# A change to a kernel

A Trainium2 kernel in raw Bass. Each change is traced through the code before it is run; then its result is given, and at the end why.

## The inputs

From the reference program:

~~~python
D_MODEL = 1024
BATCH = 1
SEQ = 256
DEPTH = 1
MIX_WIDTH = D_MODEL
FNET_WIDTH = MIX_WIDTH // 2
FNET_GROUPS = 4
FNET_GROUP_DIM = FNET_WIDTH // FNET_GROUPS
HEAD_DIM = 64
N_Q_HEADS = (MIX_WIDTH - FNET_WIDTH) // HEAD_DIM
N_KV_HEADS = 2
GQA_GROUP = N_Q_HEADS // N_KV_HEADS
ATTN_WIDTH = N_Q_HEADS * HEAD_DIM
KV_WIDTH = N_KV_HEADS * HEAD_DIM
IN_WIDTH = FNET_WIDTH + ATTN_WIDTH + 2 * KV_WIDTH
D_FF = 2752
GRID_W = 64
AXIS_DIM = HEAD_DIM // 2
ROPE_THETA = 10000.0
Q_BLOCK = 128
EPS = 1e-6
DEPTH_2 = 2
N_A = DEPTH_2 // 2
N_B = DEPTH_2 - N_A
CONV_W = 3
N_HEADS = 8
HEAD_DIM_2 = D_MODEL // N_HEADS
BLOCK = 256
TOPK = 3
Q_CHUNK = 32
ROT_DIM = HEAD_DIM_2 // 4
ROPE_THETA_2 = 500000.0
MEM_LEN = 256
MEM_HEADS = 4
MEM_HEAD_DIM = D_MODEL // MEM_HEADS
D_FF_2 = ((8 * D_MODEL + 3 * 256 - 1) // (3 * 256)) * 256
_drawn_inputs = setup_inputs
def setup_inputs(seed=0):
    out = dict(first_inputs(seed))
    for name, value in second_inputs(seed + 1).items():
        if name != "x":
            out[name + "_2"] = value
    return out
def setup_inputs(seed=0):
    import zlib
    import numpy as np
    out = dict(_drawn_inputs(seed))
    spreads = {}
    factors = {'fnet_b': 2.73,
     'q_norm': 8.0,
     'k_norm': 8.0,
     'norm_mem_2': 8.0,
     'norm_memkv_2': 8.0,
     'norm_ffn_2': 3.566,
     'norm_final_2': 2.799,
     'kv_norm_2': 8.0}
    for name, (base, spread) in spreads.items():
        noise = np.random.default_rng([zlib.crc32(name.encode()), seed]).standard_normal(out[name].shape)
        drawn = base * np.exp(spread * noise) if base else spread * noise
        out[name] = __import__('jax').numpy.asarray(drawn.astype(out[name].dtype))
    for name, factor in factors.items():
        out[name] = (out[name] * factor).astype(out[name].dtype)
    return out
~~~

## The kernel

This version passes the check below. Parts that the changes do not touch are left out, as marked.

~~~python
from contextlib import ExitStack
import numpy as np
import concourse.bass as bass
from concourse import mybir
F32 = mybir.dt.float32
F32R = mybir.dt.float32r
I32 = mybir.dt.int32
ALU = mybir.AluOpType
ACT = mybir.ActivationFunctionType
AX = mybir.AxisListType
P = 128
S = 256
D = 1024
KB = D // P
KP = KB // 2
NT = S // P
TILE = 16
RING = 3
FF = 22
PEEL = 4
EPS = 1e-6
GQ_DIM, MEM_DIM, MOBA_DIM = 64, 256, 128
GQ_HEADS = 10
# ... lines 24 to 28 left out
STREAM = [
# ... lines 30 to 34 left out
WRITES = ["down0", "w_out", "down1", "conv_out", "mem_o0", "down2", "moba_o", "mem_o1", "down3"]
WRITE = {n: i for i, n in enumerate(WRITES)}
DOWNS = {n: i for i, n in enumerate([w for w in WRITES if w.startswith("down")])}
FIRST, COUNT, ROT = {}, {}, {}
# ... lines 39 to 57 left out
def columns(table):
    at, out = 0, {}
    for name, n in table:
        out[name] = (at, at + n)
        at += n
    return out, at
# ... lines 64 to 73 stand in the diff
UNITS = {"gqa": 8, "mem0": 4, "moba": 8, "mem1": 4}
UNIT0 = {"gqa": 0, "mem0": 8, "moba": 12, "mem1": 20}
SCALE = {"gqa": GQ_DIM ** -0.5, "mem0": MEM_DIM ** -0.5, "moba": MOBA_DIM ** -0.5, "mem1": MEM_DIM ** -0.5}
# ... lines 77 to 85 left out
def program(nc, weights, x_t, mem_t, vectors, consts, fourier, fnet_w, positions, out_t):
    ctx = ExitStack()
    with ctx:
        def sb(name, shape, dt=F32):
            return ctx.enter_context(nc.sbuf_tensor(name, shape, dt))
        def sem(name):
            return ctx.enter_context(nc.semaphore(name))
        raw = [sb(f"raw{i}", [P, TILE, P]) for i in range(RING)]
        w_hi = [sb(f"w_hi{i}", [P, TILE, P], F32R) for i in range(RING)]
        w_lo = [sb(f"w_lo{i}", [P, TILE, P], F32R) for i in range(RING)]
        x = sb("x", [P, KB, S])
        mem = sb("mem", [P, KB, S])
        work = sb("work", [P, KB, S])
        xn_hi = sb("xn_hi", [P, KB, S], F32R)
        xn_lo = sb("xn_lo", [P, KB, S], F32R)
        mn_hi = sb("mn_hi", [P, KB, S], F32R)
        mn_lo = sb("mn_lo", [P, KB, S], F32R)
        h_hi = sb("h_hi", [P, FF, S], F32R)
        h_lo = sb("h_lo", [P, FF, S], F32R)
        q_t = sb("q_t", [P, KB, S])
        k_t = sb("k_t", [P, KB, S])
        v_s = sb("v_s", [P, NT, D])
        vec = sb("vec", [P, NV])
# ... lines 109 to 114 stand in the diff
        r_x = sb("r_x", [P, S])
        r_m = sb("r_m", [P, S])
        diag = sb("diag", [P, NT, P])
        scratch = sb("scratch", [P, 8, S])
        small = sb("small", [P, 2, 4, NT])
# ... lines 120 to 126 stand in the diff
        probs_t = [scratch[:, 4 + 2 * i:6 + 2 * i, :] for i in range(2)]
        conv_s = [scratch[:, 0:2, :], scratch[:, 2:4, :]]
        tap_s = scratch[:, 4:6, :]
        gv_t, gk_t, f_w = q_t[:, 4, :], q_t[:, 5, :], q_t[:, 6:8, :].rearrange("p a (b d) -> p (a b) d", d=P)
# ... lines 131 to 133 left out
        bank = [ctx.enter_context(nc.psum_tensor(f"bank{i}", [P, 2, S], F32)) for i in range(8)]
        rot = bank[0:3]
        stat_bank = bank[3]
        acc = bank[4:8]
        def v(name, i=0):
            if name == "gain2":
                return gain2[:, i:i + 1]
            a = VCOL[name][0] + i
            return vec[:, a:a + 1]
        def c(name):
            a, b = CCOL[name]
# ... lines 145 to 153 stand in the diff
        ones_set, pads_set = sem("ones_set"), sem("pads_set")
        weight_hi, weight_lo = sem("weight_hi"), sem("weight_lo")
        tile_done = sem("tile_done")
        drained = sem("drained")
        acc_done = sem("acc_done")
# ... lines 159 to 165 stand in the diff
        qk_squared, qk_sum, qk_root, qk_spread, qk_normed, qk_rotated, qk_done = (
            sem(n) for n in ("qk_squared", "qk_sum", "qk_root", "qk_spread", "qk_normed", "qk_rotated", "qk_done"))
        v_turned, v_copied = sem("v_turned"), sem("v_copied")
        f_feat, f_feat_copied, f_seq, f_seq_copied, f_out, f_rounded, f_split = (
            sem(n) for n in ("f_feat", "f_feat_copied", "f_seq", "f_seq_copied", "f_out", "f_rounded", "f_split"))
        a_scores, a_max, a_exp, a_probs, a_turned, a_turned_copied, a_out, a_rounded, a_split = (
            sem(n) for n in ("a_scores", "a_max", "a_exp", "a_probs", "a_turned", "a_turned_copied", "a_out",
                             "a_rounded", "a_split"))
        y_whole, y_rounded, y_split = sem("y_whole"), sem("y_rounded"), sem("y_split")
        rope_rotated, rope_done = sem("rope_rotated"), sem("rope_done")
        out_ready, stored = sem("out_ready"), sem("stored")
# ... lines 177 to 179 left out
        def plan(kind):
            units = []
            for n in range(UNITS[kind]):
                if kind == "gqa":
                    b, half = GQ_UNITS[n]
# ... lines 185 to 190 left out
                else:
                    parts = PARTS[kind]
                    units.append(dict(q=[q_t[:, 2 * n + i, :] for i in range(2)],
                                      k=[k_t[:, 2 * n + i, :] for i in range(2)],
                                      v=[v_s[:, :, (2 * n + i) * P:(2 * n + i + 1) * P] for i in range(2)],
                                      rows=slice(0, P), blocks=(2 * n, 2 * n + 2), causal=False,
                                      qk_tile=max(parts.index(p) for p in (("q", n), ("k", n)) if p in parts),
                                      v_tile=parts.index(("v", n))))
            return units
# ... lines 200 to 210 stand in the diff
                for s in range(RING):
                    sp.wait_ge(weight_lo, RING * i + s - RING + 1)
                    sp.dma_start(raw[s][:], weights[RING * i + s]).then_inc(landed[s], 16)
            sp.dma_start(mem[:], mem_t).then_inc(mem_landed, 16)
            for name, dst in (("dft_feature", v_s[:, 0, 256:512]), ("dft_cos", v_s[:, 0, 512:1024]),
                              ("dft_sin", v_s[:, 1, 512:1024])):
                a, b = FCOL[name]
                sp.dma_start(dst, fourier[:, a:b]).then_inc(fourier_landed, 16)
            sp.dma_start(f_w, fnet_w).then_inc(fourier_landed, 16)
            with sp.Fori(4, TILES // RING) as i:
                for s in range(RING):
                    sp.wait_ge(weight_lo, RING * i + s - RING + 1)
                    sp.dma_start(raw[s][:], weights[RING * i + s]).then_inc(landed[s], 16)
            for t in range(TILES // RING * RING, TILES):
                sp.wait_ge(weight_lo, t - RING + 1)
                sp.dma_start(raw[t % RING][:], weights[t]).then_inc(landed[t % RING], 16)
            for b in range(KP):
                sp.wait_ge(out_ready, b + 1)
                sp.dma_start(out_t[:, pair(b), :], work[:, pair(b), :]).then_inc(stored, 16)
            sp.wait_ge(stored, 16 * KP)
# ... lines 231 to 265 stand in the diff
                r = ROT[name] + j
# ... lines 267 to 302 stand in the diff
                        pe.wait_ge(drained, 3 * i + (r0 + PEEL + q - 2))
                        square_tile(3 * i + (t0 + PEEL + q), rot[(r0 + PEEL + q) % 3], xn_hi, xn_lo,
                                    slot=(t0 + PEEL + q) % RING)
            def down(n, early=None, late=None):
                t0 = FIRST[f"down{n}"]
                w = WRITE[f"down{n}"]
                def blocks(slot, row, order, start, stop):
                    for k, m in order:
                        mm = products(acc[m // 2][:, m % 2, :], w_hi[slot][:, k * KB + m, :], w_lo[slot][:, k * KB + m, :],
                                      h_hi[:, row + k, :], h_lo[:, row + k, :], start and k == 0 and m % 2 == 0, stop and k == 1)
                        if stop and k == 1 and m % 2 and m < KB - 1:
                            mm.then_inc(acc_done, 1)
                    mm.then_inc(tile_done, 1)
                by_row = [(k, m) for k in range(2) for m in range(KB)]
                pe.wait_ge(weight_lo, t0 + 1)
                pe.wait_ge(h_split, FF * n + 2)
                if w:
                    pe.wait_ge(written, KP * w)
# ... lines 321 to 323 left out
                with pe.Fori(0, FF // 2 // 3) as i:
                    for q in range(3):
                        pe.wait_ge(weight_lo, 3 * i + (t0 + 2 + q))
# ... lines 327 to 330 left out
                pe.wait_ge(weight_lo, t0 + FF // 2)
                pe.wait_ge(h_split, FF * n + FF)
                blocks((t0 + FF // 2 - 1) % RING, FF - 2, [(k, m) for m in range(KB) for k in range(2)], False, True)
            def residual(name, ready):
                pe.wait_ge(written, KP * WRITE[name])
                for b in range(KP):
                    square_tile(FIRST[name] + b, acc[b], h_hi, h_lo, ready=ready if b == 0 else None)
            def part(kind, j, **more):
                what = PARTS[kind][j][0]
                t, out = FIRST[kind] + j, rotating(kind, j)
                if kind == "moba":
                    src = (h_hi[:, KB:2 * KB, :], h_lo[:, KB:2 * KB, :]) if what == "q" else (xn_hi, xn_lo)
                else:
                    src = (xn_hi, xn_lo) if what == "q" else (mn_hi, mn_lo)
# ... lines 345 to 348 left out
            def attention(kind, after_first=None):
                u0, units = UNIT0[kind], plan(kind)
                def scores(n):
# ... lines 352 to 360 left out
                    for t in range(NT):
                        keys = (t + 1) * P if a["causal"] else S
                        for i, (q, k) in enumerate(zip(a["q"], a["k"])):
                            mm = pe.matmul(acc[u % 2][:, t, 0:keys], q[:, t * P:(t + 1) * P], k[:, 0:keys],
                                           start=i == 0, stop=i == len(a["q"]) - 1)
                    mm.then_inc(a_scores, 1)
# ... lines 367 to 370 left out
                for n, a in enumerate(units):
# ... lines 372 to 377 left out
                    for t in range(NT):
                        for kt in range(t + 1 if a["causal"] else NT):
                            mm = pe.transpose(acc[2][:, kt, t * P:(t + 1) * P], probs[u % 2][:, t, kt * P:(kt + 1) * P],
                                              c("ident"))
                    mm.then_inc(a_turned, 1)
# ... lines 383 to 389 left out
                    for i, val in enumerate(a["v"]):
                        for kt in range(NT):
                            q0 = kt * P if a["causal"] else 0
                            mm = pe.matmul(acc[3][:, i, q0:S], val[:, kt, :], probs_t[u % 2][:, kt, q0:S],
                                           start=kt == 0, stop=kt == NT - 1, skip_group_check=True)
                    mm.then_inc(a_out, 1)
# ... lines 396 to 400 left out
            def head_sums():
                pe.wait_ge(qk_squared, 3)
                for t in range(NT):
                    for b in range(GQ_HEADS // 2):
                        at = GQ_HEADS * t + 2 * b
                        mm = pe.matmul(stat_bank[:, 0, at:at + 2], qk_sq[b][:, t * P:(t + 1) * P], c("head_ones"),
                                       start=True, stop=True)
                mm.then_inc(qk_sum, 1)
            for j in range(5):
                square_tile(FIRST["w_in"] + j, rotating("w_in", j), xn_hi, xn_lo, ready=operand("mix") if j == 0 else None,
                            midway=(None, lambda: spread_factor("mix"), None, None, head_sums)[j])
                if j == 0:
                    sums("mix")
            for n in range(NT):
                mm = pe.transpose(acc[3][:, 0, n * P:(n + 1) * P], gv_t[:, n * P:(n + 1) * P], c("ident"))
            mm.then_inc(v_turned, 1)
            def feature_sums(g):
# ... lines 418 to 420 left out
                for n in range(NT):
                    mm = pe.matmul(rot[0][:, n, :], work[:, g, n * P:(n + 1) * P], dft_feature, start=True, stop=True)
                mm.then_inc(f_feat, 1)
# ... lines 424 to 426 left out
            for h in range(GQ_HEADS):
                b, rows = h // 2, slice(h % 2 * GQ_DIM, (h % 2 + 1) * GQ_DIM)
                for t in range(NT):
                    at = GQ_HEADS * t + h
                    mm = pe.matmul(acc[(b + 1) // 2][rows, (b + 1) % 2, t * P:(t + 1) * P],
                                   root[:, 1, at:at + 1].to_broadcast([P, GQ_DIM]), c("ident"), start=True, stop=True)
                if h in (1, 5, 9):
                    mm.then_inc(qk_spread, 1)
            for g in range(4):
# ... lines 436 to 439 left out
                for n in range(NT):
                    pe.matmul(rot[1][:, 0, :], f_s[:, n, 0:P], dft_cos[:, n, :], start=n == 0, stop=False)
                    mm = pe.matmul(rot[1][:, 0, :], f_s[:, n, P:2 * P], dft_sin[:, n, :], start=False, stop=n == NT - 1)
                mm.then_inc(f_seq, 1)
                if g < 3:
# ... lines 445 to 448 left out
                    dst = stat_bank[:, 0, :] if g == 0 else stat_bank[:]
                    pe.matmul(dst, c("rotate"), qk[g], start=True, stop=True).then_inc(qk_rotated, 1)
# ... lines 451 to 456 left out
            attention("gqa")
            residual("w_out", lambda k: [(f_split, 4)] if k == 0 else [(a_split, UNIT0["gqa"] + 2 * (k - 3))] if k >= 4 else [])
            gate_up(1, "ffn2")
# ... lines 460 to 468 stand in the diff
                for j in range(AHEAD[kind]):
                    part(kind, j, ready=operand(kind) if j == 1 else None,
                         midway=(lambda: spread_factor(kind)) if j == 1 else None) if j else part(kind, j)
                    if j == 0:
                        sums(kind)
# ... lines 474 to 476 left out
            gate_up(2, "ffn0")
            down(2)
            def rotate_group(what, part_t, j):
                g = ROPE[what] + j
                pe.wait_ge(drained, ROT["moba"] + MOBA.index((what, j)) + 1)
# ... lines 482 to 488 stand in the diff
                part("moba", j, ready=operand("kv") if j == 0 else operand("mix1") if j == KP else None,
                     midway=(lambda: spread_factor("mix1")) if j == 1 else None)
                if j == 0:
                    sums("mix1")
                elif j > 1:
                    what, i = MOBA[j - 2]
                    rotate_group(what, k_t if what == "k" else q_t, i)
            rotate_group("q", q_t, KP - 2)
            attention("moba", after_first=lambda: rotate_group("q", q_t, KP - 1))
            residual("moba_o", lambda k: [(a_split, UNIT0["moba"] + k + 1)])
            memory_attention(1)
            gate_up(3, "ffn1")
            down(3)
            sums("final")
            spread_factor("final")
# ... lines 504 to 515 stand in the diff
            def after(t):
                split(t + RING)
            def round_pair(b, src, gain, hi):
# ... lines 519 to 543 stand in the diff
                    split(t + RING, slot, turn)
                    act.wait_ge(drained, j + (r0 + 1))
                    act.activation(gu_s[buf][:, 0, :], gu_s[buf][:, 0, :], ACT.Silu).then_inc(gated, 1)
                    act.wait_ge(whole, j + (FF * n + 1))
                    act.activation(h_hi[:, j, :], gu_s[buf][:, 0, :], ACT.Copy).then_inc(h_rounded, 1)
                for j in range(PEEL):
                    tile(t0 + j, j, j % 3, (t0 + j) % RING, (t0 + j) // RING + 1)
# ... lines 551 to 554 left out
            def down_splits(n):
                t0 = FIRST[f"down{n}"]
# ... lines 557 to 560 left out
            def attention(kind):
                u0, units, scale = UNIT0[kind], plan(kind), SCALE[kind]
# ... lines 563 to 573 left out
                for n, a in enumerate(units):
# ... lines 575 to 582 left out
                    if a["causal"]:
                        act.activation(probs_t[u % 2][:, 0, :], acc[2][:, 0, :], ACT.Copy)
                        act.activation(probs_t[u % 2][:, 1, P:S], acc[2][:, 1, P:S], ACT.Copy).then_inc(a_turned_copied, 1)
                    else:
                        act.activation(probs_t[u % 2], acc[2][:], ACT.Copy).then_inc(a_turned_copied, 1)
# ... lines 588 to 604 stand in the diff
            act.wait_ge(trig_ready, 1)
            act.activation(m_sin[:], scratch[0:32, 6, :], ACT.Sin).then_inc(trig_done, 1)
            act.activation(m_cos[:], scratch[0:32, 7, :], ACT.Sin).then_inc(trig_done, 1)
            down_splits(0)
            stream("down0", "mix_norm", "mix")
            after(FIRST["w_in"] - 1)
            after(FIRST["w_in"])
            for g in range(3):
                act.wait_ge(drained, ROT["w_in"] + g + 1)
                src = gk_t if g == 0 else q_t[:, 2 * g - 2:2 * g, :]
                dst = (work[:, 4, :], work[:, 5:7, :], scratch[:, 6:8, :])[g]
                act.activation(dst, src, ACT.Square).then_inc(qk_squared, 1)
# ... lines 617 to 619 left out
            act.activation(v_s[:, :, 0:P], acc[3][:, 0, :].rearrange("p (t d) -> p t d", t=NT), ACT.Copy).then_inc(v_copied, 1)
            after(FIRST["w_in"] + 3)
            for g in range(4):
# ... lines 623 to 625 left out
                act.activation(probs[g % 2], rot[0][:], ACT.Copy).then_inc(f_feat_copied, 1)
# ... lines 627 to 629 left out
                act.activation(probs_t[g % 2][:, 0, :], rot[1][:, 0, :], ACT.Copy).then_inc(f_seq_copied, 1)
# ... lines 631 to 634 left out
            stream("w_out", "ffn2_norm", "ffn2")
            after(FIRST["gu1"] - 1)
            gate_up(1)
            after(FIRST["down1"])
# ... lines 639 to 645 stand in the diff
                act.wait_ge(y_whole, p + 1)
                act.activation(h_hi[:, pair(p), :], tap_s, ACT.Copy).then_inc(y_rounded, 1)
            stream("conv_out", "norm_mem0", "mem0")
            after(FIRST["mem0"] - 1)
            for j in range(AHEAD["mem0"]):
                after(FIRST["mem0"] + j)
            attention("mem0")
# ... lines 653 to 667 left out
            after(FIRST["mem1"] - 1)
            for j in range(AHEAD["mem1"]):
                after(FIRST["mem1"] + j)
            attention("mem1")
            stream("mem_o1", "norm_ffn1", "ffn1")
            after(FIRST["gu3"] - 1)
# ... lines 674 to 680 stand in the diff
            def link(e):
                links[0] += 1
                e.then_inc(linked, 1)
                dve.wait_ge(linked, links[0])
            def split(t, slot=None):
                if slot is None:
                    if t >= TILES:
                        return
                    slot = t % RING
                dve.wait_ge(weight_hi, t + 1)
                dve.tensor_tensor(w_lo[slot][:], raw[slot][:], w_hi[slot][:].bitcast(F32), ALU.subtract).then_inc(weight_lo, 1)
            def after(t):
                split(t + RING - 1)
# ... lines 694 to 699 left out
            def stream(write, gain, name, scale=1.0):
                for b in range(KP + 1):
                    if b < KP:
                        if write in DOWNS and b < KP - 1:
                            dve.wait_ge(acc_done, (KP - 1) * DOWNS[write] + b + 1)
                        else:
                            dve.wait_ge(tile_done, FIRST[write] + (COUNT[write] if write in DOWNS else b + 1))
                        dve.scalar_tensor_tensor(x[:, pair(b), :], acc[b][:], scale, x[:, pair(b), :],
                                                 ALU.mult, ALU.add).then_inc(written, 1)
                    if b and gain:
                        rest_pair(name, b - 1, x, gain, xn_hi, xn_lo)
                    if write not in DOWNS and b < KP - 1:
                        after(FIRST[write] + b)
            def inverse_root(n, done=None):
                m, y, t = (root[:, i, 0:n] for i in range(3))
                link(dve.tensor_scalar(y.bitcast(I32), m.bitcast(I32), 1, None, ALU.logical_shift_right))
                link(dve.tensor_scalar(y.bitcast(I32), y.bitcast(I32), -1.0, ROOT_GUESS, ALU.mult, ALU.add))
                for step in range(ROOT_STEPS):
                    link(dve.tensor_tensor(t, y, y, ALU.mult))
                    link(dve.scalar_tensor_tensor(t, t, -0.5, m, ALU.mult, ALU.mult))
                    e = dve.scalar_tensor_tensor(y, t, 1.5, y, ALU.add, ALU.mult)
                    if done is not None and step == ROOT_STEPS - 1:
                        e.then_inc(done, 1)
                    else:
                        link(e)
            def on_diagonal(col):
                for t in range(NT):
                    e = dve.tensor_scalar(diag[:, t, :], c("ident"), col[:, t:t + 1], None, ALU.mult)
                e.then_inc(factor, 1)
            def factors(name, col):
                dve.wait_ge(summed, SUM[name] + 1)
                link(dve.tensor_scalar(root[:, 0, 0:NT], stat_bank[:, 0, 0:NT], 1.0 / D, EPS, ALU.mult, ALU.add))
                inverse_root(NT)
# ... lines 733 to 741 stand in the diff
                    dve.wait_ge(tile_done, t + 1)
                    dve.tensor_tensor(gu_s[buf], rot[block_of][:], both(r_x[:]), ALU.mult).then_inc(drained, 1)
                def multiplied(j, buf):
                    dve.wait_ge(gated, j + (FF * n + 1))
                    dve.tensor_tensor(gu_s[buf][:, 0, :], gu_s[buf][:, 0, :], gu_s[buf][:, 1, :], ALU.mult).then_inc(whole, 1)
                def rest(j, buf, count):
                    dve.wait_ge(h_rounded, count)
                    dve.tensor_tensor(h_lo[:, j, :], gu_s[buf][:, 0, :], h_hi[:, j, :].bitcast(F32), ALU.subtract).then_inc(h_split, 1)
# ... lines 750 to 759 stand in the diff
                        rest(j - 1, (j - 1) % 3, FF * n + j)
                with dve.Fori(0, (FF - PEEL) // 3) as i:
                    for q in range(3):
                        j, t = PEEL + q, t0 + PEEL + q
                        scaled(3 * i + t, j % 3, (r0 + j) % 3)
                        split(3 * i + (t + RING - 1), (t + RING - 1) % RING)
# ... lines 766 to 768 left out
            def down_splits(n):
                t0 = FIRST[f"down{n}"]
# ... lines 771 to 774 left out
            def part(kind, j):
                what, i = PARTS[kind][j]
                t, src = FIRST[kind] + j, rot[(ROT[kind] + j) % 3]
                of_memory = kind != "moba" and what != "q"
                dve.wait_ge(tile_done, t + 1)
# ... lines 780 to 783 left out
                else:
                    dst = k_t if what == "k" else q_t
# ... lines 786 to 788 left out
            def attention(kind, after_first=None):
                u0, units, scale = UNIT0[kind], plan(kind), SCALE[kind]
                def maxima(n):
# ... lines 792 to 803 left out
                    dve.tensor_scalar(low, top, -scale, None, ALU.mult).then_inc(a_max, 1)
# ... lines 805 to 813 left out
                def rest(n):
# ... lines 815 to 817 left out
                    dve.tensor_tensor(h_lo[a["rows"], b0:b1, :], acc[3][a["rows"], 0:b1 - b0, :],
                                      h_hi[a["rows"], b0:b1, :].bitcast(F32), ALU.subtract).then_inc(a_split, 1)
# ... lines 820 to 822 left out
                for n in range(len(units)):
                    if n + 1 < len(units):
                        maxima(n + 1)
                    normalise(n)
                    if n:
                        rest(n - 1)
# ... lines 829 to 841 stand in the diff
            dve.wait_ge(mem_landed, 16)
            factors("mem", col_m)
            for b in range(KP):
                rest_pair("memkv0", b, mem, "norm_memkv0", mn_hi, mn_lo)
            turn, red, quarter = scratch[0:32, 5, :], scratch[0:32, 6, :], scratch[0:32, 7, :]
# ... lines 847 to 855 left out
            dve.tensor_scalar(quarter, quarter, -1.0, float(np.pi / 2), ALU.mult, ALU.add).then_inc(trig_ready, 1)
# ... lines 857 to 860 left out
            def qkf(j):
                src = rot[(ROT["w_in"] + j) % 3]
                dve.wait_ge(tile_done, FIRST["w_in"] + j + 1)
# ... lines 864 to 866 left out
                else:
                    dst = q_t[:, 2 * j - 2:2 * j, :] if j < 3 else work[:, 2 * j - 6:2 * j - 4, :]
# ... lines 869 to 882 left out
            def head_norm_rope(g):
# ... lines 884 to 892 left out
                dve.tensor_tensor(part_t, part_t, tmp, ALU.add).then_inc(qk_done, 1)
            for g in range(4):
# ... lines 895 to 897 left out
                dve.scalar_tensor_tensor(h_lo[:, g, :], rot[2][:, 0, :], v("fnet_b", g), h_hi[:, g, :].bitcast(F32),
                                         ALU.add, ALU.subtract).then_inc(f_split, 1)
            after(FIRST["w_in"] + 4)
            attention("gqa")
            stream("w_out", "ffn2_norm", "ffn2")
            after(FIRST["gu1"] - 1)
            gate_up(1, "ffn2")
            after(FIRST["down1"])
# ... lines 906 to 931 stand in the diff
                    k, j = 2 * p + m, 3 * p + m
                    dve.wait_ge(tile_done, FIRST["conv_in"] + j + 1)
                    dve.tensor_tensor(conv_s[0], rot[(ROT["conv_in"] + j) % 3][:], both(r_x[:]), ALU.mult).then_inc(drained, 1)
# ... lines 935 to 942 left out
                    for w in (1, 0):
                        link(dve.scalar_tensor_tensor(tap, z[:, w:S + w], v("conv_w", w * KB + k), tap, ALU.mult, ALU.add))
                j = 3 * p + 2
                dve.wait_ge(tile_done, FIRST["conv_in"] + j + 1)
                dve.tensor_tensor(conv_s[1], rot[(ROT["conv_in"] + j) % 3][:], both(r_x[:]), ALU.mult).then_inc(drained, 1)
                after(FIRST["conv_in"] + j)
                dve.wait_ge(drained, ROT["conv_in"] + j + 1)
# ... lines 950 to 955 stand in the diff
                part(kind, 0)
                factors(kind, col_x)
# ... lines 958 to 975 left out
            def turn_group(what, part_t, j):
# ... lines 977 to 984 left out
                dve.tensor_tensor(head, head, tmp, ALU.add).then_inc(rope_done, 1)
# ... lines 986 to 993 left out
            after(FIRST["mem1"] - 1)
            memory_attention("mem1")
            stream("mem_o1", "norm_ffn1", "ffn1")
            after(FIRST["gu3"] - 1)
            gate_up(3, "ffn1")
            for t in range(FIRST["down3"], TILES - RING + 1):
# ... lines 1000 to 1006 stand in the diff
                e.then_inc(out_ready, 1)
def column_blocks(w):
    n = w.shape[1] // (2 * P)
    return w.reshape(KB, P, n, 2, P).transpose(2, 1, 3, 0, 4).reshape(n, P, TILE, P)
# ... lines 1011 to 1015 left out
    both = [np.pad(a, ((0, 0), (0, pad))).reshape(D, FF, 1, P) for a in (gate, up)]
    return column_blocks(np.concatenate(both, axis=2).reshape(D, 2 * FF * P))
# ... lines 1018 to 1046 left out
def kernel(**inputs):
# ... lines 1048 to 1079 left out
    weights = np.concatenate([tiles[n] for n, _ in STREAM], axis=0)
    by_block = lambda t: t.reshape(-1, P).T
    vec = {
# ... lines 1083 to 1104 left out
~~~

## The check

Each version is built for the chip and then run in the instruction-level simulator with its race detector on. The run must end, and the outputs must be finite and agree with the reference within bounds. A version can fail by a data race, a semaphore race, a deadlock, NaN or inf, wrong values, a read of memory that it has not written, or a refusal by the build. The simulator fills memory that was never written with NaN and refuses most reads of bytes that still belong to an earlier tile.

## Change 1, to the kernel above

~~~diff
--- before.py
+++ after.py
@@ -64,10 +64,10 @@
 VCOL, NV = columns(VECTORS)
 CCOL, NC = columns(CONSTS)
 FCOL, NF = columns(FOURIER)
-SUMS = ["x0", "mem", "mix", "ffn2", "mix0", "mix0g", "mem0", "ffn0", "mix1", "mem1", "ffn1", "final"]
+SUMS = ["x0", "mem", "mix", "ffn2", "mix0", "mem0", "ffn0", "mix1", "mem1", "ffn1", "final"]
 SUM = {n: i for i, n in enumerate(SUMS)}
-FACTORS = [n for n in SUMS if n != "mix0g"]
-FACTOR = {n: i for i, n in enumerate(FACTORS)}
+FOLDED = [n for n in SUMS if n not in ("mix0", "final")]
+FOLD = {n: i for i, n in enumerate(FOLDED)}
 OPERANDS = ["x0", "memkv0", "mix", "ffn2", "mix0", "mem0", "ffn0", "memkv1", "kv", "mix1", "mem1", "ffn1"]
 OPERAND = {n: i for i, n in enumerate(OPERANDS)}
 GQ_UNITS = [(b, half) for b in range(4) for half in range(2)]
@@ -109,6 +109,7 @@
         con = sb("con", [P, NC])
         ones = sb("ones", [P, P])
         gain2 = sb("gain2", [P, KB])
+        weigh = sb("weigh", [P, KB, 2])
         m_cos = sb("m_cos", [32, S])
         m_sin = sb("m_sin", [32, S])
         pos = m_cos[:].bitcast(I32)
@@ -120,7 +121,7 @@
         root = sb("root", [P, 3, 2 * GQ_HEADS])
         col_x = sb("col_x", [P, NT])
         col_m = sb("col_m", [P, NT])
-        col_2 = sb("col_2", [P, 2, NT])
+        col_1 = sb("col_1", [P, NT])
         z_s = sb("z_s", [P, 2, S + 2])
         gu_s = [scratch[:, 2 * i:2 * i + 2, :] for i in range(3)]
         probs = [scratch[:, 2 * i:2 * i + 2, :] for i in range(2)]
@@ -145,9 +146,13 @@
             return con[:, a:b]
         def both(t, n=2, rows=P):
             return t.rearrange("p (o s) -> p o s", o=1).to_broadcast([rows, n, S])
+        def rows_of(tile, k0, k1):
+            return tile.rearrange("p (m k) c -> p m k c", m=2)[:, :, k0:k1, :]
         def pair(b):
             return slice(2 * b, 2 * b + 2)
         landed = [sem(f"weights_landed{i}") for i in range(RING)]
+        start_landed = [sem(f"start_landed{i}") for i in range(KP + 2)]
+        start_hi, start_lo = sem("start_hi"), sem("start_lo")
         x_landed = [sem(f"x_landed{b}") for b in range(KP)]
         vec_landed, mem_landed, const_landed = sem("vec_landed"), sem("mem_landed"), sem("const_landed")
         fourier_landed = sem("fourier_landed")
@@ -159,7 +164,7 @@
         gated, whole, h_rounded, h_split = sem("gated"), sem("whole"), sem("h_rounded"), sem("h_split")
         written = sem("written")
         rounded, split_done = sem("rounded"), sem("split_done")
-        squared, summed, sums_read = sem("squared"), sem("summed"), sem("sums_read")
+        squared, folded, summed = sem("squared"), sem("folded"), sem("summed")
         factor, spread, spread_read = sem("factor"), sem("spread"), sem("spread_read")
         linked = sem("linked")
         trig_ready, trig_done = sem("trig_ready"), sem("trig_done")
@@ -200,11 +205,12 @@
         block = ctx.enter_context(nc.Block())
         @block.sync
         def _(sp):
-            sp.dma_start(raw[0][:], weights[0]).then_inc(landed[0], 16)
-            for b in range(KP):
-                sp.dma_start(x[:, pair(b), :], x_t[:, pair(b), :]).then_inc(x_landed[b], 16)
-            for t in range(1, RING):
-                sp.dma_start(raw[t][:], weights[t]).then_inc(landed[t], 16)
+            for b in range(KP):
+                sp.dma_start(rows_of(raw[0][:], 2 * b, 2 * b + 2), rows_of(weights[0], 2 * b, 2 * b + 2)).then_inc(start_landed[b], 16)
+            for i in range(2):
+                a, b = i * KB // 2, (i + 1) * KB // 2
+                sp.dma_start(rows_of(raw[1][:], a, b), rows_of(weights[1], a, b)).then_inc(start_landed[KP + i], 16)
+            sp.dma_start(raw[2][:], weights[2]).then_inc(landed[2], 16)
             sp.dma_start(con[:], consts).then_inc(const_landed, 16)
             sp.dma_start(pos, positions).then_inc(const_landed, 16)
             with sp.Fori(1, 4) as i:
@@ -231,35 +237,46 @@
         @block.gpsimd
         def _(pool):
             pool.memset(ones[:], 1.0).then_inc(ones_set, 1)
+            pool.memset(weigh[:, :, 0:1], 1.0).then_inc(ones_set, 1)
             pool.memset(z_s[:, :, 0:2], 0.0).then_inc(pads_set, 1)
+            for i, name in enumerate(FOLDED):
+                for b in range(1, KP):
+                    pool.wait_ge(squared, KP * SUM[name] + b + 1)
+                    if b > 1:
+                        pool.wait_ge(folded, (KP - 1) * i + b - 1)
+                    pool.tensor_tensor(work[:, 0:2, :], work[:, 0:2, :], work[:, pair(b), :], ALU.add).then_inc(folded, 1)
         @block.tensor
         def _(pe):
             def products(out, hi, lo, rhs_hi, rhs_lo, first, last):
                 pe.matmul(out, hi, rhs_hi, start=first, stop=False, skip_group_check=True)
                 pe.matmul(out, hi, rhs_lo, start=False, stop=False, skip_group_check=True)
                 return pe.matmul(out, lo, rhs_hi, start=False, stop=last, skip_group_check=True)
-            def square_tile(t, out, a_hi, a_lo, slot=None, ready=None, midway=None):
+            def square_tile(t, out, a_hi, a_lo, slot=None, ready=None, midway=None, in_parts=False, ks=(0, KB)):
                 slot = t % RING if slot is None else slot
-                pe.wait_ge(weight_lo, t + 1)
-                for k in range(KB):
+                if ks[0] == 0 and not in_parts:
+                    pe.wait_ge(weight_lo, t + 1)
+                for k in range(*ks):
                     if ready is not None:
                         for s, value in ready(k):
                             pe.wait_ge(s, value)
-                    if midway is not None and k == KB // 2:
+                    if midway is not None and k == KB - 3:
                         midway()
                     for m in range(2):
                         mm = products(out[:, m, :], w_hi[slot][:, m * KB + k, :], w_lo[slot][:, m * KB + k, :],
                                       a_hi[:, k, :], a_lo[:, k, :], k == 0 and m == 0, k == KB - 1)
-                mm.then_inc(tile_done, 1)
-            def value_tile(t, out, a_hi, a_lo):
+                if ks[1] == KB:
+                    mm.then_inc(tile_done, 1)
+            def value_tile(t, out, a_hi, a_lo, ks=(0, KB)):
                 wh, wl = (w[t % RING][:].rearrange("p (m k) c -> p k m c", m=2) for w in (w_hi, w_lo))
-                pe.wait_ge(weight_lo, t + 1)
-                for k in range(KB):
+                if ks[0] == 0:
+                    pe.wait_ge(weight_lo, t + 1)
+                for k in range(*ks):
                     for n in range(NT):
                         o = out[:, n, :].rearrange("p (m c) -> p m c", m=2)
                         mm = products(o, a_hi[:, k, n * P:(n + 1) * P], a_lo[:, k, n * P:(n + 1) * P],
                                       wh[:, k], wl[:, k], k == 0 and n == 0, k == KB - 1)
-                mm.then_inc(tile_done, 1)
+                if ks[1] == KB:
+                    mm.then_inc(tile_done, 1)
             def operand(name):
                 return lambda k: [(split_done, KP * OPERAND[name] + k // 2 + 1)] if k % 2 == 0 else []
             def rotating(name, j):
@@ -267,36 +284,40 @@
                 if r >= 3:
                     pe.wait_ge(drained, r - 2)
                 return rot[r % 3]
-            def sums(*names):
-                before = len([n for n in FACTORS if SUM[n] < SUM[names[0]]])
-                pe.wait_ge(ones_set, 1)
-                if before:
-                    pe.wait_ge(spread_read, before)
-                for i, name in enumerate(names):
-                    src = q_t if name == "mix0g" else work
-                    pe.wait_ge(squared, KP * (SUM[name] + 1))
+            def sums(name):
+                pe.wait_ge(ones_set, 2)
+                if SUM[name]:
+                    pe.wait_ge(spread_read, SUM[name])
+                blocks, cols = (2, 1) if name in FOLD else (KB, 2) if name == "mix0" else (KB, 1)
+                if name in FOLD:
+                    pe.wait_ge(folded, (KP - 1) * (FOLD[name] + 1))
+                for k in range(blocks):
+                    if name not in FOLD and k % 2 == 0:
+                        pe.wait_ge(squared, KP * SUM[name] + k // 2 + 1)
                     for n in range(NT):
-                        for k in range(KB):
-                            mm = pe.matmul(stat_bank[:, 0, NT * i + n:NT * i + n + 1], src[:, k, n * P:(n + 1) * P],
-                                           ones[:, 0:1], start=k == 0, stop=k == KB - 1)
-                    mm.then_inc(summed, 1)
-            def spread_factor(name, n=1):
-                pe.wait_ge(factor, FACTOR[name] + (2 if FACTOR[name] > FACTOR["mix0"] else 1))
+                        mm = pe.matmul(stat_bank[:, 0, cols * n:cols * (n + 1)], work[:, k, n * P:(n + 1) * P],
+                                       weigh[:, k, 0:cols], start=k == 0 and n == 0, stop=k == blocks - 1,
+                                       skip_group_check=True)
+                mm.then_inc(summed, 1)
+            def spread_diagonal(count, half):
+                pe.wait_ge(factor, count)
                 for t in range(NT):
-                    mm = pe.matmul(stat_bank[:, 1, t * P:(t + 1) * P], ones[:], diag[:, t, :], start=True, stop=True)
+                    mm = pe.matmul(stat_bank[:, half, t * P:(t + 1) * P], ones[:], diag[:, t, :], start=True, stop=True)
                 mm.then_inc(spread, 1)
-                if name == "mix0":
-                    pe.wait_ge(factor, FACTOR[name] + 2)
-                    for t in range(NT):
-                        mm = pe.matmul(stat_bank[:, 0, t * P:(t + 1) * P], ones[:], diag[:, t, :], start=True, stop=True)
-                    mm.then_inc(spread, 1)
+            def spread_factor(name):
+                spread_diagonal(SUM[name] + (2 if SUM[name] > SUM["mix0"] else 1), 1)
             def gate_up(n, name):
                 phase = f"gu{n}"
                 t0, r0 = FIRST[phase], ROT[phase]
+                at = 1 if n == 0 else 0
                 for j in range(PEEL):
-                    square_tile(t0 + j, rotating(phase, j), xn_hi, xn_lo, ready=operand(name) if j == 0 else None,
-                                midway=(lambda: spread_factor(name)) if j == 1 else None)
-                    if j == 0:
+                    ready = operand(name) if j == 0 else None
+                    if n == 0 and j < 2:
+                        ready = ((lambda k: operand(name)(k) + ([(start_lo, k // 2 + 1)] if k in (0, 2, 4) else [(weight_lo, 1)] if k == 6 else []))
+                                 if j == 0 else (lambda k: [(start_lo, KP)] if k == 0 else [(weight_lo, 2)] if k == KB // 2 else []))
+                    square_tile(t0 + j, rotating(phase, j), xn_hi, xn_lo, ready=ready, in_parts=n == 0 and j < 2,
+                                midway=(lambda: spread_factor(name)) if j == at + 1 else None)
+                    if j == at:
                         sums(name)
                 with pe.Fori(0, (FF - PEEL) // 3) as i:
                     for q in range(3):
@@ -460,9 +481,9 @@
             down(1)
             for j in range(COUNT["conv_in"]):
                 square_tile(FIRST["conv_in"] + j, rotating("conv_in", j), xn_hi, xn_lo, ready=operand("mix0") if j == 0 else None,
-                            midway=(lambda: spread_factor("mix0")) if j == 1 else None)
+                            midway=(None, lambda: spread_factor("mix0"), lambda: spread_diagonal(SUM["mix0"] + 2, 0))[j] if j < 3 else None)
                 if j == 0:
-                    sums("mix0", "mix0g")
+                    sums("mix0")
             residual("conv_out", lambda k: [(y_split, k // 2 + 1)])
             def memory_attention(layer):
                 kind = f"mem{layer}"
@@ -482,7 +503,7 @@
                 if g:
                     pe.wait_ge(rope_done, g)
                 else:
-                    pe.wait_ge(spread_read, FACTOR["mix1"] + 1)
+                    pe.wait_ge(spread_read, SUM["mix1"] + 1)
                 pe.matmul(stat_bank[0:32], c("rotate")[0:32, 0:32], part_t[0:32, pair(j), :],
                           start=True, stop=True).then_inc(rope_rotated, 1)
             for j in range(AHEAD["moba"]):
@@ -504,12 +525,14 @@
         @block.scalar
         def _(act):
             act.dma_start(vec[:], vectors).then_inc(vec_landed, 16)
+            for b in range(KP):
+                act.dma_start(x[:, pair(b), :], x_t[:, pair(b), :]).then_inc(x_landed[b], 16)
             def split(t, slot=None, turn=None):
                 if slot is None:
                     if t >= TILES:
                         return
                     slot, turn = t % RING, t // RING
-                act.wait_ge(landed[slot], 16 * (turn + 1))
+                act.wait_ge(landed[slot], 16 * (turn if slot < 2 else turn + 1))
                 if not isinstance(t, int) or t >= RING:
                     act.wait_ge(tile_done, t - (RING - 1))
                 act.activation(w_hi[slot][:], raw[slot][:], ACT.Copy).then_inc(weight_hi, 1)
@@ -519,25 +542,20 @@
                 for k in range(2 * b, 2 * b + 2):
                     e = act.activation(hi[:, k, :], src[:, k, :], ACT.Copy, scale=v(gain, k))
                 e.then_inc(rounded, 1)
-            def squares(name, src, dst, gain=None):
-                s = SUM[name]
-                if s:
-                    act.wait_ge(summed, s)
+            def square_pair(b, src):
+                act.activation(work[:, pair(b), :], src[:, pair(b), :], ACT.Square).then_inc(squared, 1)
+            def squares(name, src):
+                if SUM[name]:
+                    act.wait_ge(summed, SUM[name])
                 for b in range(KP):
-                    if gain is None:
-                        e = act.activation(dst[:, pair(b), :], src[:, pair(b), :], ACT.Square)
-                    else:
-                        for k in range(2 * b, 2 * b + 2):
-                            e = act.activation(dst[:, k, :], src[:, k, :], ACT.Square, scale=v(gain, k))
-                    e.then_inc(squared, 1)
+                    square_pair(b, src)
             def stream(write, gain, name):
                 for b in range(KP):
                     act.wait_ge(written, KP * WRITE[write] + b + 1)
-                    if gain:
-                        round_pair(b, x, gain, xn_hi)
+                    round_pair(b, x, gain, xn_hi)
                     if write not in DOWNS and b < KP - 1:
                         after(FIRST[write] + b)
-                squares(name, x, work)
+                squares(name, x)
             def gate_up(n):
                 t0, r0 = FIRST[f"gu{n}"], ROT[f"gu{n}"]
                 def tile(t, j, buf, slot, turn):
@@ -588,17 +606,22 @@
                     act.wait_ge(a_out, u + 1)
                     b0, b1 = a["blocks"]
                     act.activation(h_hi[a["rows"], b0:b1, :], acc[3][a["rows"], 0:b1 - b0, :], ACT.Copy).then_inc(a_rounded, 1)
-            split(0)
+            def start(i, tile, k0, k1, last):
+                act.wait_ge(start_landed[i], 16)
+                act.activation(rows_of(w_hi[tile][:], k0, k1), rows_of(raw[tile][:], k0, k1),
+                               ACT.Copy).then_inc(weight_hi if last else start_hi, 1)
             act.wait_ge(vec_landed, 16)
             for b in range(KP):
+                start(b, 0, 2 * b, 2 * b + 2, b == KP - 1)
                 act.wait_ge(x_landed[b], 16)
                 round_pair(b, x, "ffn1_norm", xn_hi)
-            split(1)
-            squares("x0", x, work)
-            split(2)
+            for i in range(2):
+                start(KP + i, 1, i * KB // 2, (i + 1) * KB // 2, i == 1)
+            squares("x0", x)
+            split(2, 2, 0)
             gate_up(0)
             act.wait_ge(mem_landed, 16)
-            squares("mem", mem, work)
+            squares("mem", mem)
             after(FIRST["down0"])
             for b in range(KP):
                 round_pair(b, mem, "norm_memkv0", mn_hi)
@@ -639,7 +662,6 @@
             down_splits(1)
             stream("down1", "gain2", "mix0")
             after(FIRST["conv_in"] - 1)
-            squares("mix0g", x, q_t, gain="final_norm")
             for p in range(KP):
                 for j in range(3):
                     after(FIRST["conv_in"] + 3 * p + j)
@@ -674,7 +696,10 @@
             gate_up(3)
             for t in range(FIRST["down3"], TILES - RING):
                 after(t)
-            stream("down3", None, "final")
+            act.wait_ge(summed, SUM["final"])
+            for b in range(KP):
+                act.wait_ge(written, KP * WRITE["down3"] + b + 1)
+                square_pair(b, x)
         @block.vector
         def _(dve):
             links = [0]
@@ -733,9 +758,9 @@
                 link(dve.tensor_copy(col[:], root[:, 1, 0:NT]))
                 on_diagonal(col)
             def spread_to(name, r):
-                dve.wait_ge(spread, FACTOR[name] + (2 if FACTOR[name] > FACTOR["mix0"] else 1))
+                dve.wait_ge(spread, SUM[name] + (2 if SUM[name] > SUM["mix0"] else 1))
                 dve.tensor_copy(r[:], stat_bank[:, 1, :]).then_inc(spread_read, 1)
-                dve.wait_ge(spread_read, FACTOR[name] + 1)
+                dve.wait_ge(spread_read, SUM[name] + 1)
             def gate_up(n, name):
                 t0, r0 = FIRST[f"gu{n}"], ROT[f"gu{n}"]
                 def scaled(t, buf, block_of):
@@ -750,10 +775,11 @@
                 factors(name, col_x)
                 for j in range(PEEL):
                     if j == 0:
-                        after(t0)
+                        if n:
+                            after(t0)
                         spread_to(name, r_x)
                     scaled(t0 + j, j % 3, (r0 + j) % 3)
-                    if j:
+                    if j > 1 or n and j:
                         after(t0 + j)
                     multiplied(j, j % 3)
                     if j:
@@ -829,13 +855,21 @@
                     for j in BETWEEN[kind].get(n, []):
                         part(kind, j)
                 rest(len(units) - 1)
-            split(0)
+            def start(tile, k0, k1, sem_hi, count, sem_lo):
+                dve.wait_ge(sem_hi, count)
+                dve.tensor_tensor(rows_of(w_lo[tile][:], k0, k1), rows_of(raw[tile][:], k0, k1),
+                                  rows_of(w_hi[tile][:], k0, k1).bitcast(F32), ALU.subtract).then_inc(sem_lo, 1)
             dve.wait_ge(vec_landed, 16)
             for b in range(KP):
+                start(0, 2 * b, 2 * b + 2, *((start_hi, b + 1, start_lo) if b < KP - 1 else (weight_hi, 1, weight_lo)))
                 rest_pair("x0", b, x, "ffn1_norm", xn_hi, xn_lo)
-            split(1)
+            start(1, 0, KB // 2, start_hi, KP, start_lo)
+            start(1, KB // 2, KB, weight_hi, 2, weight_lo)
             a, b = VCOL["final_norm"][0], VCOL["norm_mix0"][0]
             dve.tensor_tensor(gain2[:], vec[:, a:a + KB], vec[:, b:b + KB], ALU.mult)
+            dve.tensor_tensor(weigh[:, :, 1], vec[:, a:a + KB], vec[:, a:a + KB], ALU.mult)
+            split(2)
+            split(3)
             dve.wait_ge(const_landed, CONST_DMAS)
             gate_up(0, "x0")
             after(FIRST["down0"])
@@ -906,26 +940,19 @@
             down_splits(1)
             stream("down1", "gain2", "mix0", 0.5)
             after(FIRST["conv_in"] - 1)
-            dve.wait_ge(summed, SUM["mix0g"] + 1)
-            r1, sq2 = col_2[:, 0, :], col_2[:, 1, :]
-            link(dve.tensor_scalar(root[:, 0, 0:NT], stat_bank[:, 0, 0:NT], 1.0 / D, EPS, ALU.mult, ALU.add))
-            inverse_root(NT)
-            link(dve.tensor_copy(r1, root[:, 1, 0:NT]))
-            link(dve.tensor_tensor(sq2, r1, r1, ALU.mult))
-            link(dve.tensor_tensor(sq2, stat_bank[:, 0, NT:2 * NT], sq2, ALU.mult))
-            link(dve.tensor_scalar(root[:, 0, 0:NT], sq2, 1.0 / D, EPS, ALU.mult, ALU.add))
-            inverse_root(NT)
-            link(dve.tensor_tensor(col_x[:], root[:, 1, 0:NT], r1, ALU.mult))
+            dve.wait_ge(summed, SUM["mix0"] + 1)
+            sq = stat_bank[:, 0, 0:2 * NT].rearrange("p (t w) -> p t w", w=2)
+            link(dve.tensor_scalar(root[:, 0, 0:NT], sq[:, :, 0], 1.0 / D, EPS, ALU.mult, ALU.add))
+            link(dve.tensor_scalar(root[:, 2, 0:NT], root[:, 0, 0:NT], EPS, None, ALU.mult))
+            link(dve.scalar_tensor_tensor(root[:, 0, NT:2 * NT], sq[:, :, 1], 1.0 / D, root[:, 2, 0:NT], ALU.mult, ALU.add))
+            inverse_root(2 * NT)
+            dve.tensor_copy(col_1[:], root[:, 1, 0:NT])
+            link(dve.tensor_copy(col_x[:], root[:, 1, NT:2 * NT]))
             on_diagonal(col_x)
             after(FIRST["conv_in"])
-            spread_at = FACTOR["mix0"] + 1
-            dve.wait_ge(spread, spread_at)
-            on_diagonal(r1)
-            dve.wait_ge(spread, spread_at + 1)
+            dve.wait_ge(spread, SUM["mix0"] + 1)
             link(dve.tensor_copy(r_x[:], stat_bank[:, 1, :]))
-            for k in range(KB):
-                e = dve.scalar_tensor_tensor(x[:, k, :], x[:, k, :], v("final_norm", k), stat_bank[:, 0, :], ALU.mult, ALU.mult)
-            e.then_inc(spread_read, 1)
+            on_diagonal(col_1)
             dve.wait_ge(pads_set, 1)
             for p in range(KP):
                 for m in range(2):
@@ -950,6 +977,11 @@
                 dve.tensor_tensor(tap_s, tap_s, conv_s[1], ALU.mult).then_inc(y_whole, 1)
                 dve.wait_ge(y_rounded, p + 1)
                 dve.tensor_tensor(h_lo[:, pair(p), :], tap_s, h_hi[:, pair(p), :].bitcast(F32), ALU.subtract).then_inc(y_split, 1)
+                if p == 0:
+                    dve.wait_ge(spread, SUM["mix0"] + 2)
+                    for k in range(KB):
+                        e = dve.scalar_tensor_tensor(x[:, k, :], x[:, k, :], v("final_norm", k), stat_bank[:, 0, :], ALU.mult, ALU.mult)
+                    e.then_inc(spread_read, 1)
             stream("conv_out", "norm_mem0", "mem0")
             after(FIRST["mem0"] - 1)
             def memory_attention(kind):
@@ -1000,7 +1032,7 @@
                 after(t)
             stream("down3", None, "final")
             factors("final", col_x)
-            dve.wait_ge(spread, FACTOR["final"] + 2)
+            dve.wait_ge(spread, SUM["final"] + 2)
             for b in range(KP):
                 for k in range(2 * b, 2 * b + 2):
                     e = dve.scalar_tensor_tensor(work[:, k, :], x[:, k, :], v("norm_final", k), stat_bank[:, 1, :], ALU.mult, ALU.mult)
~~~

### Trace

1. The hunks in order.
   - Tables: `mix0g` leaves `SUMS`; `FOLDED` replaces `FACTORS`.
   - SBUF: `weigh` [P,8,2] is new; `col_2` becomes `col_1`.
   - Helper and semaphores: `rows_of`, six `start_landed`, `start_hi`, `start_lo` and `folded` are new; `sums_read` goes.
   - SP: tiles 0 and 1 load in four and two parts; the x loads move to the scalar queue.
   - Pool: a third memset, of `weigh`, then adds in `work`.
   - PE: `ks`/`in_parts`, `midway` at k=5, new `sums`, `spread_diagonal`, and the gu0 and conv_in schedules.
   - ACT: landed counts, `squares`, `start`, and the final stream.
   - DVE: `spread_to`, the gu0 split order, `start`, `weigh`, the mix0 factors, and a later rescale of x.

2. Start parts. `rows_of` views 16 rows as (m 2, k 8), and `square_tile` indexes `m * KB + k`, so part b covers k=2b and 2b+1 for both m. ACT increments `start_hi` for b=0,1,2 and `weight_hi` at b=3. Tile 1 then gives `start_hi`=4 and `weight_hi`=2. DVE waits for start_hi 1,2,3, weight_hi 1, start_hi 4, weight_hi 2, and gives start_lo 1,2,3, weight_lo 1, start_lo 4, weight_lo 2. PE tile 0 waits start_lo 1,2,3 at k=0,2,4 and weight_lo 1 at k=6. Tile 1 waits start_lo 4 at k=0 and weight_lo 2 at k=4. Every part has its wait.

3. Operand shapes: DVE gets [128,2,2,128] or [128,2,4,128], which is three free dims, and k with c is contiguous. The Trainium skill's DVE scalar-operand page gives this instruction three 3-D patterns, with partitions carried apart according to its SBUF page. The views fit. The DMAs match in shape on both sides.

4. Is raw[0] reloaded too early, and do the landed counts shift correctly? SP waits weight_lo>=1 for t=3. That increment follows DVE's last read of tile 0, which itself followed ACT's read through `weight_hi`. The first increment of `landed[0]` is now t=3 with turn=1, and ACT waits 16*1. For slot 2, t=2 waits 16 and t=5 waits 32, matching its retained first load. In the loops `slot` is passed as an integer and only `turn` varies. The body of ACT's `down_splits` is left out.

5. The gu0 order on DVE is split(2), split(3), factors, then spread_to. Does split(3) block? It needs weight_hi 4, which ACT gives at the head of its tile 0, `split(t + RING, slot, turn)`, after tile_done>=1 and landed[0]>=16. PE tile 0 needs neither. The write of w_lo[0] is thereby also after tile 0's reads. `if n:` and `j > 1 or n and j` drop exactly the old split(2) and split(3), and j=2 does split(4). No tile is split twice.

6. PE for gu0 runs tiles 0 and 1, sums, then tile 2 with the spread at k=5. Tiles 0, 1, 2 use rot 0, 1, 2 with no `drained` wait. Tile 2 needs weight_lo 3, available before DVE's factors. Tile 3 needs drained 1, which DVE gives after spread 1. The chain has no cycle.

7. Pool folding. For name i, b=1 waits squared>=4*SUM+2, so pairs 0 and 1 are present. b=2 waits squared +3 and folded 3i+1; b=3 waits squared +4 and folded 3i+2. PE waits folded 3(i+1), e.g. 3 for x0, 6 for mem, and 15 for mem0 (index 4). The in-place add keeps partitions, and the waits order each add after the last. ACT overwrites `work` only after summed>=SUM[name]; that matmul came after the folds. ACT order x0, mem, down0, w_out, down1, conv_out and onward matches the table as far as printed. Other writers of `work` (such as the `qkf` destinations) sit partly in left-out lines; those printed follow the mix factors in dataflow, and summed now implies folded.

8. `sums` writes PSUM with k outermost, and start only at k=0,n=0. The Trainium skill's PSUM page says the first flag clears the bits of the whole bank and a later unflagged matmul overwrites where a bit is clear. At k=0,n=1 columns `cols:2*cols` therefore overwrite, and later k add. Half 1 keeps its data, and `spread_read` guards it. Columns are 0 and 1 when cols=1, and 0..3 for mix0, read as (t w).

9. Who writes `weigh`? Pool writes column 0 (ones_set 2, waited on by PE). DVE writes column 1 after vec_landed, before split(2); DVE is strict FIFO, and PE has long passed weight_lo 3 when mix0 reads it. The two unsynchronised writers touch interleaved but distinct 4-byte words, so they share no byte.

10. The mix0 arithmetic: m=S1/D+eps, second=S2/D+eps*m, col_x=1/sqrt(second). Before, r1/sqrt(r1²·S2/D+eps) with r1²=1/m; multiplying through gives the same value. root has 20 columns and 4 are used. root[:,2] is read before `inverse_root` reuses it, with a link between. The unlinked `col_1` copy precedes the linked `col_x` copy and is read after more links.

11. Counts. factor: x0 1, mem 2, mix 3, ffn2 4, mix0 5, col_1 6, mem0 7, final 12. PE waits 5 in tile j=1 and 6 in j=2. spread is 5, then 6. `SUM > SUM["mix0"]` adds 2 for mem0 onward. spread_read: mix0 gives its one increment at the rescale, so `sums("mem0")` waits 5 and rope waits SUM["mix1"]+1=8. These agree.

12. Bank and diag around mix0. DVE links the r_x copy out of half 1, then increments factor to 6, and PE writes half 0 only after that. `diag` is overwritten only after spread 5. DVE reads half 0 after spread 6, and PE next touches stat_bank after spread_read 5. Could DVE hang on spread 6? It has already consumed tile j=2, whose k=5 issued it; tile 2's weight comes from `after(FIRST["conv_in"] - 1)` on ACT and `after(FIRST["conv_in"])` or earlier on DVE. Closed.

13. The later rescale of x: ACT's reads (round_pair, squares mix0) precede summed 5, which DVE waited on. The next access is `stream("conv_out")` on DVE itself, after the links of p=1..3. Pads and conv work do not read x.

14. Final: ACT waits summed 10, then squares pair b after written; PE waits squared 41..44. DVE's output into `work` waits spread 12, after those sums. The tensors' sizes grow by 56 bytes a partition, and semaphores by eight. Hidden uses of the removed names cannot be seen.

15. No fault is found. The riskiest new access is PE's read of the DVE-written `weigh[:, :, 1]`, closed by the later `split(2)` increment of weight_lo on the same FIFO engine. Next is Pool's in-place folding, closed by `pe.wait_ge(folded, ...)` before summed. The version is expected to pass; the residue lies in left-out lines.

Verdict before the run: it passes the check (chance of passing: 88 in 100).

### Result

The version passed the check.

## Why change 1 passed

A near version failed with a data race:

~~~text
PsumBankConflict: PSUM bank conflict (core 0): PE WRITE(bank3) and the earlier DVE READ(bank3) both use PSUM bank 3, partitions 0-31, and nothing orders them: the earlier instruction is DVE instruction #454 and engine PE is only synchronized with DVE instructions through #453.
Prior Instruction I-9371 : DVE TensorCopy out=[dt.float32@r_x_set:[[256, 128], [1, 256]]] in=[dt.float32@bank3_set+256:[[512, 128], [1, 256]]]  update:S[linked]++1
[cut]
~~~

From that version to this one:

~~~diff
--- before.py
+++ after.py
@@ -952,6 +952,6 @@
             after(FIRST["conv_in"])
             dve.wait_ge(spread, SUM["mix0"] + 1)
+            link(dve.tensor_copy(r_x[:], stat_bank[:, 1, :]))
             on_diagonal(col_1)
-            link(dve.tensor_copy(r_x[:], stat_bank[:, 1, :]))
             dve.wait_ge(pads_set, 1)
             for p in range(KP):
~~~

The easiest place to break is bank 3 around mix0. DVE reads its half 1 in `link(dve.tensor_copy(r_x[:], stat_bank[:, 1, :]))`. PE then writes half 0 of the same bank in `spread_diagonal(SUM["mix0"] + 2, 0)`, behind only `pe.wait_ge(factor, count)` with count 6 as its new ordering against DVE. `on_diagonal(col_1)` gives that sixth increment.

In this version the copy and its `linked` wait stand before `on_diagonal(col_1)`, so factor 6 implies that the read has ended.

The near version swaps the two lines. Factor 6 then comes from the instruction just before the copy, and PE may write while DVE reads. The message says this: DVE instruction #454 is a TensorCopy from `bank3_set+256` into `r_x_set` that updates `linked`, and PE is synchronized only through #453.

The bytes are disjoint, but the rule is by bank. The Trainium skill's PSUM page says that two engines on one bank and quadrant collide even at disjoint columns, with an error and wrong or dropped data. The message applies the same rule for partitions 0-31. A chip run of the near version was not run.

The trace in hindsight. The forecast was right. Step 12 decided it: "DVE links the r_x copy out of half 1, then increments factor to 6" is exactly the order that the near version loses. Recounted: factor 5 then 6 at mix0, folded 15 after mem0, squared 41 to 44 and spread 12 at the end, and 56 more bytes per partition in the tensors' sizes, all hold. Step 15 ranked the `weigh` read as riskiest, while the near failure lay in step 12's place. The pass settles, for the simulator, the doubts on `weigh`, the Pool folding and the operand views. Steps 4, 7 and 14 touched left-out lines and said so.

To carry over. When PE gains a write to one half of a PSUM bank whose other half DVE still reads, check that the increment PE waits on comes after the completed read, not merely after the data that PE needs.
